# A change to a kernel

A Trainium2 kernel in Tile. Each change is traced through the code before it is run; then its result is given, and at the end why.

## The inputs

From the reference program:

~~~python
D_MODEL = 1024
BATCH = 1
SEQ = 512
DEPTH = 1
DEC_BATCH = 8
DEC_SEQ = 1
PAST_LEN = 4096
PAGE_SIZE = 128
PLE_DIM = 256
GDN_HEADS = 8
GDN_DK = 64
GDN_DV = 64
GDN_WIDTH = GDN_HEADS * GDN_DV
GDN_QK_DIM = GDN_HEADS * GDN_DK
CONV_WIDTH = 4
CONV_DIM = 2 * GDN_QK_DIM + GDN_WIDTH
GDN_CHUNK = 64
MLA_HEADS = 8
MLA_NOPE = 64
MLA_ROPE = 32
MLA_VDIM = 64
MLA_QK = MLA_NOPE + MLA_ROPE
MLA_WIDTH = MLA_HEADS * MLA_VDIM
Q_LORA = 384
KV_LORA = 256
ROPE_THETA = 10000.0
ATTN_SCALE = MLA_QK ** -0.5
Q_BLOCK = 128
MIX_WIDTH = GDN_WIDTH + MLA_WIDTH
D_FF = -(-8 * D_MODEL // (3 * 256)) * 256
IN_SPLITS = (CONV_DIM, CONV_DIM + GDN_HEADS, CONV_DIM + 2 * GDN_HEADS,
             CONV_DIM + 2 * GDN_HEADS + GDN_WIDTH,
             CONV_DIM + 2 * GDN_HEADS + GDN_WIDTH + Q_LORA)
IN_DIM = IN_SPLITS[-1] + KV_LORA + MLA_ROPE
EPS = 1e-6
kernel_name = 'hybrid_gdn_mla_parallel_heads_step'
~~~

The reference program's inputs, by name, type and shape:

~~~text
x_prompt: float32 [1, 512, 1024]
x_sample: float32 [8, 1, 1024]
cache_ckv: float32 [1, 320, 128, 256]
cache_krope: float32 [1, 320, 128, 32]
state_gdn: float32 [1, 8, 8, 64, 64]
state_conv: float32 [1, 8, 3, 1536]
page_table: int32 [8, 32]
p_prompt: float32 [1, 1, 512, 256]
p_sample: float32 [1, 8, 1, 256]
g_attn: float32 [1, 1024]
w_in: float32 [1, 1024, 2736]
w_conv: float32 [1, 4, 1536]
gdn_a_log: float32 [1, 8]
gdn_dt_bias: float32 [1, 8]
g_gdn_out: float32 [1, 64]
g_q_a: float32 [1, 384]
w_q_b: float32 [1, 384, 768]
g_q_nope: float32 [1, 64]
g_q_rope: float32 [1, 32]
g_kv_a: float32 [1, 256]
g_k_rope: float32 [1, 32]
w_kv_b: float32 [1, 256, 1024]
g_k_nope: float32 [1, 64]
w_o: float32 [1, 1024, 1024]
g_ffn: float32 [1, 1024]
w_ffn_gate: float32 [1, 1024, 2816]
w_ffn_up: float32 [1, 1024, 2816]
w_ffn_down: float32 [1, 2816, 1024]
g_ple: float32 [1, 1024]
w_ple_gate: float32 [1, 1024, 1024]
w_ple_proj: float32 [1, 256, 1024]
~~~

## The kernel

This version passes the check below. Parts that the changes do not touch are left out, as marked.

~~~python
import numpy as np
from contextlib import ExitStack
import concourse.bass as bass
import concourse.tile as tile
from concourse import mybir
F32 = mybir.dt.float32
F32R = mybir.dt.float32r
I32 = mybir.dt.int32
AF = mybir.ActivationFunctionType
ALU = mybir.AluOpType
AX = mybir.AxisListType
PSUM = bass.MemoryType.PSUM
DRAM = bass.MemoryType.DRAM
P = 128
TC = dict(schedule_with_timeline_sim=True)
D = 1024
SEQ = 512
NB = 8
NT = SEQ + NB
HN = NT // 2
H = 8
DFF = 2816
CONV = 1536
EPS = 1e-6
SCALE = 96 ** -0.5
NEG = -1.0e30
NTL = 33
C_ID, C_MI, C_MS, C_CM = 0, 128, 192, 256
C_COS, C_SIN, C_TRI, C_BLK = 384, 464, 544, 672
C_SEL, C_Z, C_PM, C_MB, C_BO, C_BD, C_PAD, C_S2 = 800, 808, 936, 937, 945, 1073, 1077, 1078
C_W = C_S2 + 512
# ... lines 32 to 59 left out
def kern(tc, I, O, dbg=None, stop=99):
# ... lines 61 to 63 left out
    def pool(name, bufs=1, space=None, side=None):
        kw = dict(name=name, bufs=bufs)
        if side is not None:
            kw["side"] = side
        if space is not None:
            kw["space"] = space
        return tc.tile_pool(**kw)
    def debug(name, ap):
        if dbg is not None:
            dbg(name, ap)
    def f(t):
        return t.bitcast(F32)
    def bc(ap, n):
        ap = ap.unsqueeze(ap.ndim)
        return ap.to_broadcast(list(ap.shape[:-1]) + [n])
# ... lines 79 to 84 left out
        for _ in range(3):
# ... lines 86 to 94 left out
    def load_w(wp, src, k, n, name, bufs_raw=3, tag="w", bufs=2):
        raw = wp.tile([P, k, n], F32, tag=tag + "raw", name=name + "_r", bufs=bufs_raw)
        nc.sync.dma_start(raw, src.rearrange("(k p) n -> p k n", p=P))
        return split_w(wp, raw, k, n, name, tag, bufs)
    def split_w(wp, raw, k, n, name, tag="w", bufs=2):
        hi = wp.tile([P, k, n], F32R, tag=tag + "hi", name=name + "_h", bufs=bufs)
        lo = wp.tile([P, k, n], F32R, tag=tag + "lo", name=name + "_l", bufs=bufs)
        sc.activation(hi, raw, AF.Copy)
        gp.tensor_tensor(out=lo, in0=raw, in1=f(hi), op=ALU.subtract)
        return hi, lo
# ... lines 105 to 111 left out
    def mm2(name):
        return ps_mm.tile([P, 2, 512], F32, tag="mm", name=name)
    def psc(name):
        return ps_c.tile([P, 512], F32, tag="psc", name=name)
    def pss(name):
        return ps_s.tile([P, 512], F32, tag="pss", name=name)
    def psf(q, name):
        return ps_f[q].tile([P, 512], F32, tag=f"psf{q}", name=name)
# ... lines 120 to 123 left out
    kq = stp.tile([P, 2, 4, NT], F32, name="kq")
    oTm = stp.tile([P, 4, NT], F32, name="oTm")
# ... lines 126 to 128 left out
    k_nat = midp.tile([P, 4, 512], F32, name="k_nat")
    v_nat = midp.tile([P, 4, 512], F32, name="v_nat")
    ss_k = midp.tile([P, 4, 8], F32, name="ss_k")
    ss_q = midp.tile([P, 4, 8], F32, name="ss_q")
    ctail = midp.tile([P, 12, 11], F32, name="ctail")
    ysm = midp.tile([P, 12, 8], F32, name="ysm")
    px = ExitStack()
    xp = px.enter_context(pool("xp", side="right"))
    xh = xp.tile([P, 8, NT], F32R, name="xh")
    xl = xp.tile([P, 8, NT], F32R, name="xl")
    rb = xp.tile([P, NT], F32, name="rb")
    rin = xp.tile([P, 5], F32, name="rin")
    wkh = dcp.tile([P, 2, 2, 264], F32R, name="wkh")
    wkl = dcp.tile([P, 2, 2, 264], F32R, name="wkl")
    qah = dcp.tile([P, 2, 2, 8, 4], F32R, name="qah")
    qal = dcp.tile([P, 2, 2, 8, 4], F32R, name="qal")
    bd = dcp.tile([P, 8, 4, 8], F32, name="bd")
    s_new = dcp.tile([P, 8], F32, name="s_new")
    cnew = dcp.tile([NB, 256], F32, name="cnew")
    ab = dcp.tile([P, 5, 16], F32, name="ab")
    idx = dcp.tile([P, 64], I32, name="idx")
    xT_d = dram.tile([P, 8, NT], F32, name="xT_d")
    zs_d = dram.tile([P, 4, NT], F32, name="zs_d")
    q_d = dram.tile([P, 4, 8, 96], F32, name="q_d")
    k_d = dram.tile([P, 4, 8, 96], F32, name="k_d")
    v_d = dram.tile([P, 4, 8, 2, 64], F32, name="v_d")
# ... lines 155 to 157 left out
    natB = m0.tile([P, 5, 304], F32, name="natB")
    natA = m0.tile([P, 5, 384], F32, name="natA")
# ... lines 160 to 164 left out
    warm = keep.tile([P, 1], F32, name="warm")
    gp.memset(warm, 0.0)
    sc.activation(warm, warm, AF.Copy)
    cst = keep.tile([P, C_S2], F32, name="cst")
# ... lines 169 to 171 left out
    def load_x(t):
        xn.append(xq.tile([P, D], F32, tag="xn", name=f"xn{t}", bufs=5))
        src = I["x_prompt"][0, t * P:(t + 1) * P, :] if t < 4 else I["x_sample"].rearrange("b o d -> (b o) d")
        nc.sync.dma_start(xn[t] if t < 4 else xn[t][:NB], src)
    R_GF, R_GP, R_GQ, R_GO, R_WC = 0, 8, 16, 19, 20
    NR = R_WC + 48
    rows = nj.tile([NR, P], F32, name="rows")
    ga8 = nj.tile([8, P], F32, name="ga8")
    ga = keep.tile([P, 8], F32, name="ga")
# ... lines 181 to 187 left out
    for lab, n_ in (("B", 304), ("A", 384)):
        wAB[lab] = (nw.tile([P, 8, n_], F32R, name=f"w{lab}_h"), nw.tile([P, 8, n_], F32R, name=f"w{lab}_l"))
    def load_nat(lab, q):
        hi, lo = wAB[lab]
        n_ = hi.shape[-1]
        raw = nx.tile([P, 4, n_], F32, tag="wraw", name=f"w{lab}{q}_r", bufs=2)
# ... lines 194 to 215 left out
    cols = keep.tile([P, NR], F32, name="cols")
# ... lines 217 to 220 left out
    def wtap(i, j):
        return cols[:, R_WC + 12 * j + i:R_WC + 12 * j + i + 1]
    nc.sync.dma_start(cst[:, P:C_S2], I["cst"][:, P:C_S2])
    V_Q, V_KN, V_KR, V_KV, V_AL, V_DT = 0, 96, 160, 192, 448, 456
    vecs = keep.tile([P, 464], F32, name="vecs")
# ... lines 226 to 230 left out
    st = m0.tile([P, 3, 5], F32, name="st")
    st0 = m0.tile([P, 3, 5], F32, name="st0")
    st1 = m0.tile([P, 3, 5], F32, name="st1")
    rst = m0.tile([P, 3, 5], F32, name="rst")
    ve.memset(st, 1.0)
    ssx = m0.tile([P, 5], F32, name="ssx")
    r0 = m0.tile([P, 5], F32, name="r0")
    r1 = m0.tile([P, 5], F32, name="r1")
    ve.memset(ssx, 1.0)
    for t in range(5):
# ... lines 241 to 246 left out
        xg = nx.tile([P, 8, P], F32, tag="xg", name=f"xg{t}", bufs=1)[:, :, :m]
# ... lines 248 to 250 left out
        xr = nx.tile([P, 8, P], F32, tag="junk", name=f"xr{t}", bufs=2)[:, :, :m]
        ve.tensor_copy(xr, p3)
        nc.sync.dma_start(xT_d[:, :, ts_], xr)
    for lab in ("B", "A"):
        for t in range(5) if lab == "A" else ():
            m = P if t < 4 else NB
            junk = nj.tile([P, D], F32, tag="junk2", name=f"junk{t}", bufs=1)
# ... lines 258 to 261 left out
        for t in range(5):
# ... lines 263 to 270 left out
            for q, c0, c1 in parts:
                junk = nj.tile([P, 384], F32, tag="jk", name=f"jk{lab}{t}{q}", bufs=1)
                sc.activation(junk[:m, :c1 - c0], nat[:m, t, c0:c1], AF.Square, accum_out=st[:m, q, t:t + 1])
    prb = mm2("ps_rb")
    for t in range(5):
        n = P if t < 4 else NB
        dg = m0.tile([P, P], F32, tag="dg", name=f"dg{t}", bufs=1)
# ... lines 278 to 284 left out
    ptT = m0.tile([4, 64], I32, name="ptT")
    ptf = m0.tile([4, 64], F32, name="ptf")
# ... lines 287 to 292 left out
    wkT = mb.tile([P, 4, 256], F32, name="wkT")
    qs = mb.tile([NB, 8, 96], F32, name="qs")
    ks = mb.tile([NB, 8, 96], F32, name="ks")
    krn = mb.tile([P, 5, 32], F32, name="krn")
    def to_T(mp, src, K, name, g=None):
        hi = mp.tile([P, K, NT], F32R, name=name + "h")
        lo = mp.tile([P, K, NT], F32R, name=name + "l")
        def split(i_, k, sl):
            if g is None:
                sc.activation(hi[:, k, sl], i_, AF.Copy)
                ve.tensor_tensor(out=lo[:, k, sl], in0=i_, in1=f(hi)[:, k, sl], op=ALU.subtract)
            else:
                gk = cols[:, g + k:g + k + 1]
                sc.activation(hi[:, k, sl], i_, AF.Copy, scale=gk)
                ve.scalar_tensor_tensor(out=lo[:, k, sl], in0=i_, scalar=gk, in1=f(hi)[:, k, sl],
                                        op0=ALU.mult, op1=ALU.subtract)
# ... lines 309 to 321 left out
    def rope(mp, dst, src, t0, n, h, name, m=P):
        cc, ss = (cst[:m, c + 16 * t0:c + 16 * (t0 + n)].rearrange("p (t c) -> p t c", t=n).unsqueeze(2)
                  .to_broadcast([m, n, h, 16]) for c in (C_COS, C_SIN))
        ta, tb, td = (mp.tile([P, 4 * h, 16], F32, tag=f"rope{q}", name=f"{name}{q}", bufs=1)[:m, :n * h]
                      .rearrange("p (t h) c -> p t h c", t=n) for q in range(3))
        x1, x2 = src[:, :, :, 0:16], src[:, :, :, 16:32]
        ve.tensor_tensor(out=ta, in0=x1, in1=cc, op=ALU.mult)
        ve.tensor_tensor(out=tb, in0=x2, in1=ss, op=ALU.mult)
        ve.tensor_tensor(out=td, in0=x1, in1=ss, op=ALU.mult)
        ve.tensor_tensor(out=dst[:, :, :, 0:16], in0=ta, in1=tb, op=ALU.subtract)
        ve.tensor_tensor(out=ta, in0=x2, in1=cc, op=ALU.mult)
        ve.tensor_tensor(out=dst[:, :, :, 16:32], in0=td, in1=ta, op=ALU.add)
    def latent_norm(parts):
        for q, n_ in parts:
            for _ in range(2):
                ve.tensor_tensor(out=st[:, q, :], in0=st[:, q, :], in1=rin, op=ALU.mult)
            rsqrt(rst[:, q, :], st[:, q, :], 1.0 / n_, st0[:, q, :], st1[:, q, :])
            ve.tensor_tensor(out=rst[:, q, :], in0=rst[:, q, :], in1=rin, op=ALU.mult)
    def latent_heads():
# ... lines 341 to 362 left out
        wkc = mk.tile([P, 2, 512], F32, name="wkc")
        wv = mk.tile([P, 2, 512], F32, name="wv")
# ... lines 365 to 370 left out
        wvh, wvl = split_w(mk, wv, 2, 512, "wv", tag="wvs", bufs=1)
        cT = yield from to_T(mk, natB[:, :, 0:256], 2, "cT")
        for j2 in range(2):
            pq = psf(j2, f"ps_wkT{j2}")
# ... lines 375 to 380 left out
        rq = [mb.tile([P, 5, 8], F32, name=f"rq{q}") for q in range(4)]
# ... lines 382 to 384 left out
        for t in range(5):
# ... lines 386 to 395 left out
            kn = mk.tile([P, 8, 96], F32, tag="kn", name=f"kn{t}", bufs=4) if t < 4 else ks
            k3 = ps[:m].rearrange("p (h c) -> p h c", h=8)
            sq = mk.tile([P, 8, 64], F32, tag="sqk", name=f"sqk{t}", bufs=1)
# ... lines 399 to 401 left out
            if t < 4:
# ... lines 403 to 408 left out
                vs = mk.tile([P, 8, 2, 64], F32R, tag="vs", name=f"vs{t}", bufs=1)
# ... lines 410 to 426 left out
        def samples_q():
            st_ = [mq.tile([NB, 768], F32, tag="sq_", name=f"sq_{q}", bufs=1) for q in range(4)]
# ... lines 429 to 437 left out
            qgT = mq.tile([P, 4, 8], F32, name="qgT")
            ve.tensor_copy(qgT, pq[:, :32].rearrange("p (j b) -> p j b", j=4))
            yield
            qabs = mq.tile([P, 2, 2, 8, 4], F32, name="qabs")
# ... lines 442 to 461 left out
            qrT = mq.tile([P, 8, 8], F32, name="qrT")
# ... lines 463 to 471 left out
        for t in range(5):
            m = P if t < 4 else NB
            ve.tensor_scalar(out=natA[:m, t, :], in0=natA[:m, t, :], scalar1=rst[:m, 2, t:t + 1], scalar2=None,
                             op0=ALU.mult)
        qT = yield from to_T(mq, natA, 3, "qaT", R_GQ)
        for hf in range(2):
            w = load_w(mq, I["w_q_b"][0][:, hf * 384:(hf + 1) * 384], 3, 384, f"wqb{hf}", bufs_raw=1, tag="wq", bufs=1)
            qn = mq.tile([P, 4, 4, 96], F32, tag="qn", name=f"qn{hf}", bufs=2)
            qsh = qs[:, hf * 4:(hf + 1) * 4]
            for t in range(5):
                m = P if t < 4 else NB
                ts_ = slice(t * P, t * P + m)
                ps = psf(t % 2, f"ps_q{hf}{t}")
                for k in range(3):
                    for a, b in ((0, 0), (1, 0), (0, 1)):
                        te.matmul(ps[:m, :384], qT[a][:, k, ts_], w[b][:, k, :], start=k == 0 and a + b == 0,
                                  stop=k == 2 and b == 1)
                q3 = ps[:m, :384].rearrange("p (h c) -> p h c", h=4)
                sq = mq.tile([P, 4, 96], F32, tag="sqq", name=f"sqq{hf}{t}", bufs=1)
                sc.activation(sq[:m], q3, AF.Square)
                sc.activation(qn[:, t] if t < 4 else qsh, q3, AF.Copy)
                yield
                ve.tensor_reduce(out=rq[0][:m, t, 0:4], in_=sq[:m, :, 0:64], axis=AX.X, op=ALU.add)
                ve.tensor_reduce(out=rq[0][:m, t, 4:8], in_=sq[:m, :, 64:96], axis=AX.X, op=ALU.add)
            ve.tensor_scalar(out=rq[0][:, :, 4:8], in0=rq[0][:, :, 4:8], scalar1=2.0, scalar2=None, op0=ALU.mult)
            rsqrt(rq[1], rq[0], 1.0 / 64, rq[2], rq[3])
            yield
            for t in (4, 0, 1, 2, 3):
                m = P if t < 4 else NB
                x = qn[:, t] if t < 4 else qsh
                ve.tensor_tensor(out=x[:, :, 0:64], in0=x[:, :, 0:64], in1=bc(rq[1][:m, t, 0:4], 64), op=ALU.mult)
                ve.tensor_tensor(out=x[:, :, 64:96], in0=x[:, :, 64:96], in1=bc(rq[1][:m, t, 4:8], 32), op=ALU.mult)
                gp.tensor_tensor(out=x, in0=x, in1=vecs[:m, V_Q:V_Q + 96].unsqueeze(1).to_broadcast([m, 4, 96]),
                                 op=ALU.mult)
                yield
                if t == 4:
                    rope(mq, qsh[:, :, 64:96].unsqueeze(1), qsh[:, :, 64:96].unsqueeze(1), 4, 1, 4, f"rqs{hf}", NB)
                    if hf:
                        yield from samples_q()
            rope(mq, qn[:, :, :, 64:96], qn[:, :, :, 64:96], 0, 4, 4, f"rq{hf}")
            nc.sync.dma_start(q_d[:, :, hf * 4:(hf + 1) * 4, :], qn)
            yield
        pq_.close()
    pd_ = ExitStack()
    NRAW, NKR = 11, 11
    ckv_rows = I["cache_ckv"].rearrange("o n (r t) c -> (o n r) (t c)", t=4)
    kr_rows = I["cache_krope"].rearrange("o n (r t) c -> (o n r) (t c)", t=4)
    raws, krs, dpool = {}, {}, []
    released = [0]
    early = 2
    kr_early = dcp.tile([P, early, P], F32, name="kr_early")
    def gathers():
        n = early if not dpool else min(NB * 8, NRAW + max(early, released[0]))
        while len(raws) < n:
            G = len(raws)
            if G < early:
                raws[G] = oTm.rearrange("p j t -> p (j t)")[:, G * 1024:(G + 1) * 1024].rearrange("p (t c) -> p t c", t=4)
                krs[G] = kr_early[:, G, :]
            else:
                raws[G] = dpool[1].tile([P, 4, 256], F32, tag="raw", name=f"raw{G}", bufs=NRAW)
                krs[G] = dpool[1].tile([P, P], F32, tag="kr", name=f"kr{G}", bufs=NKR)
            off = bass.IndirectOffsetOnAxis(ap=idx[:, G:G + 1], axis=0)
            with tc.high_priority(1500):
                gp.indirect_dma_start(out=raws[G].rearrange("p t c -> p (t c)"), out_offset=None, in_=ckv_rows,
                                      in_offset=off)
                gp.indirect_dma_start(out=krs[G], out_offset=None, in_=kr_rows, in_offset=off)
    def after_heads():
        pm0.close()
        for q in range(2):
            dpool.append(pd_.enter_context(pool(f"d{q}")))
        dpool.append(pd_.enter_context(pool("d2", 2)))
        gathers()
    wk = px.enter_context(pool("wk", 2, side="right"))
    cv = px.enter_context(pool("cv", 2, side="right"))
    def load_win(i):
        c0 = i * P if i < 12 else CONV + 16 + (i - 12) * P
        return [load_w(wk, w_in[q * 512:(q + 1) * 512, c0:c0 + P], 4, P, f"win{i}{q}", bufs_raw=2, bufs=3) for q in range(2)]
    def project_qkv(tiles):
        conv = iter(())
        for i in tiles:
            w = load_win(i)
            ct = cv.tile([P, NT], F32, tag="ct", name=f"ct{i}")
            for hf in range(2):
                ps = psf(hf, f"ps_in{i}{hf}")
                for q in range(2):
                    for k in range(4):
                        for a, b in ((0, 0), (0, 1), (1, 0)):
                            te.matmul(ps[:, :HN], w[q][a][:, k, :], (xh, xl)[b][:, q * 4 + k, hf * HN:(hf + 1) * HN],
                                      start=q + k + a + b == 0, stop=q + k == 4 and a == 1)
                    if q:
                        sl = slice(hf * HN, (hf + 1) * HN)
                        ve.tensor_tensor(out=ct[:, sl], in0=ps[:, :HN], in1=rb[:, sl], op=ALU.mult)
                    next(conv, None)
                    yield
            for _ in conv:
                pass
            conv = convolve(i, ct, psf(0, f"ps_n{i}"))
        for _ in conv:
            yield
    def convolve(i, ct, pn):
        sc.activation(ctail[:, i, :], ct[:, NT - 11:NT], AF.Copy)
        y = cv.tile([P, SEQ], F32, tag="y", name=f"y{i}")
        sc.activation(y, ct[:, :SEQ], AF.Copy, scale=wtap(i, 3))
        for j in (2, 1, 0):
            s = 3 - j
            ve.scalar_tensor_tensor(out=y[:, s:], in0=ct[:, :SEQ - s], scalar=wtap(i, j), in1=y[:, s:],
                                    op0=ALU.mult, op1=ALU.add)
            if j == 1:
                yield
        th = cv.tile([P, NT], F32, tag="th", name=f"th{i}")[:, :SEQ]
        sc.activation(th, y, AF.Tanh)
        yield
        dst = kq[:, 1 - i // 4, i % 4, :SEQ] if i < 8 else y
        ve.scalar_tensor_tensor(out=dst, in0=th, scalar=1.0, in1=y, op0=ALU.add, op1=ALU.mult)
        for t in range(4):
            te.transpose(pn[:, t * P:(t + 1) * P], dst[:, t * P:(t + 1) * P], ident)
        pn4 = pn.rearrange("p (t c) -> p t c", t=4)
        j = i % 4
        if i >= 4:
            sc.activation((k_nat if i < 8 else v_nat)[:, :, j * P:(j + 1) * P], pn4, AF.Copy)
        if i < 8:
            sq = cv.tile([P, NT], F32, tag="th", name=f"sqn{i}")[:, :SEQ]
            sc.activation(sq, pn, AF.Square)
            yield
            ve.tensor_reduce(out=(ss_k if i >= 4 else ss_q)[:, :, 2 * j:2 * j + 2],
                             in_=sq.rearrange("p (t h c) -> p t h c", t=4, h=2), axis=AX.X, op=ALU.add)
        yield
    gathers()
    side = latent_heads()
    conv = iter(())
    for i in (4, 12, 5, 13, 6, 14, 7, 15):
        w = load_win(i)
        ps = mm2(f"ps_in{i}")
        for k in range(8):
            for a, b in ((0, 0), (0, 1), (1, 0)):
                for hf in range(2):
                    te.matmul(ps[:, hf, :HN], w[k // 4][a][:, k % 4, :], (xh, xl)[b][:, k, hf * HN:(hf + 1) * HN],
                              start=k == 0 and a + b == 0, stop=k == 7 and a == 1)
            next(side, None)
            next(conv, None)
        ct = cv.tile([P, NT], F32, tag="ct", name=f"ct{i}")
        ve.tensor_tensor(out=ct.rearrange("p (a n) -> p a n", a=2), in0=ps[:, :, :HN], in1=rb2, op=ALU.mult)
        if i < 12:
            conv = convolve(i, ct, psc(f"ps_n{i}"))
            continue
        th = cv.tile([P, NT], F32, tag="th", name=f"thz{i}")
        sc.activation(th, ct, AF.Tanh, scale=0.5)
        ve.scalar_tensor_tensor(out=th, in0=th, scalar=1.0, in1=ct, op0=ALU.add, op1=ALU.mult)
        nc.sync.dma_start(zs_d[:, i - 12, :], th)
    for _ in side:
        pass
    after_heads()
    d0 = dpool[0]
    pw = d0.tile([P, NTL, 32], F32, name="pw")
    ls = d0.tile([P, 4, 32], F32, name="ls")
    olT = d0.tile([P, 2, 8, NB], F32, name="olT")
    gp.memset(pw, 0.0)
    gp.memset(ls, 0.0)
    def prompt_heads():
        mh = mhp[0]
        for h in range(8):
            vv = mh.tile([P, 4, P], F32R, tag="vv", name=f"vv{h}")
            nc.sync.dma_start(f(vv), v_d[:, :, h].rearrange("p t a c -> p t (a c)"))
            parts = []
            for src, lab in ((q_d, "q"), (k_d, "k")):
                nat = mh.tile([P, 4, 96], F32, tag=lab + "n", name=f"{lab}n{h}", bufs=1)
                nc.sync.dma_start(nat, src[:, :, h, :])
                pk = psf(0, f"ps_{lab}T{h}")
                for t in range(4):
                    te.transpose(pk[:96, t * P:(t + 1) * P], nat[:, t, :], ident)
                hi = mh.tile([96, SEQ], F32R, tag=lab + "h", name=f"{lab}Th{h}", bufs=1)
                lo = mh.tile([96, SEQ], F32R, tag=lab + "l", name=f"{lab}Tl{h}", bufs=1)
                sc.activation(hi, pk[:96, :], AF.Copy)
                ve.tensor_tensor(out=lo, in0=pk[:96, :], in1=f(hi), op=ALU.subtract)
                parts.append((hi, lo))
                yield
            Q, K = parts
            off = (0, 512, 896, 1152)
            pth = mh.tile([P, 1280], F32R, tag="pth", name=f"pth{h}", bufs=1)
            ptl = mh.tile([P, 1280], F32R, tag="ptl", name=f"ptl{h}", bufs=1)
            for i in range(4):
                n_ = (i + 1) * P
                qs = slice(i * P, n_)
                s_ = psf(0, f"ps_sc{h}{i}")[:, :n_]
                te.matmul(s_, Q[0][:, qs], K[0][:, :n_], start=True, stop=False)
                te.matmul(s_, Q[0][:, qs], K[1][:, :n_], start=False, stop=False)
                te.matmul(s_, Q[1][:, qs], K[0][:, :n_], start=False, stop=True)
                ve.tensor_tensor(out=s_[:, qs], in0=s_[:, qs], in1=cst[:, C_CM:C_CM + P], op=ALU.add)
                mx = mh.tile([P, 3], F32, tag="mx", name=f"mx{h}{i}", bufs=4)
                ve.tensor_reduce(out=mx[:, 0:1], in_=s_, axis=AX.X, op=ALU.max)
                ve.tensor_scalar(out=mx[:, 0:1], in0=mx[:, 0:1], scalar1=-SCALE, scalar2=None, op0=ALU.mult)
                pe_ = mh.tile([P, SEQ], F32, tag="pe", name=f"pe{h}{i}")
                sc.activation(pe_[:, :n_], s_, AF.Exp, bias=mx[:, 0:1], scale=SCALE, accum_out=mx[:, 1:2])
                yield
                ve.reciprocal(mx[:, 2:3], mx[:, 1:2])
                sc.activation(pe_[:, :n_], pe_[:, :n_], AF.Copy, scale=mx[:, 2:3])
                pt = psf(0, f"ps_pT{h}{i}")
                for j in range(i + 1):
                    te.transpose(pt[:, j * P:(j + 1) * P], pe_[:, j * P:(j + 1) * P], ident)
                for j in range(i + 1):
                    o = slice(off[j] + (i - j) * P, off[j] + (i - j + 1) * P)
                    sc.activation(pth[:, o], pt[:, j * P:(j + 1) * P], AF.Copy)
                    ve.tensor_tensor(out=ptl[:, o], in0=pt[:, j * P:(j + 1) * P], in1=f(pth)[:, o], op=ALU.subtract)
                yield
            acc = psf(0, f"ps_o{h}")
            for j in range(4):
                w_ = SEQ - j * P
                for n2, b in enumerate((pth, ptl)):
                    te.matmul(acc[:, j * P:], vv[:, j, :], b[:, off[j]:off[j] + w_], start=j == 0 and n2 == 0,
                              stop=j == 3 and n2 == 1)
            e = (h % 2) * 64
            o_ = oTm[e:e + 64, h // 2, 0:SEQ]
            sc.activation(o_, acc[64:128, :], AF.Copy)
            ve.tensor_tensor(out=o_, in0=acc[0:64, :], in1=o_, op=ALU.add)
            yield
        if stop == 2:
            debug("oTm", oTm[:, :, 0:512])
    fac_d = dram.tile([48, SEQ], F32, name="fac_d")
    A_d = dram.tile([2, 64, 32, 32], F32, name="A_d")
    T_d = dram.tile([2, 64, 32, 32], F32, name="T_d")
    X_d = dram.tile([64, 32, 32], F32, name="X_d")
    ys_d = dram.tile([NB, 8, 3, 64], F32, name="ys_d")
    gb_d = dram.tile([NB, 8, 2], F32, name="gb_d")
    os_d = dram.tile([NB, 512], F32, name="os_d")
    rn_d = dram.tile([8, NT], F32, name="rn_d")
    def delta_rule():
        pg = ExitStack()
        g0 = pg.enter_context(pool("g0", side="right"))
        qkT = g0.tile([P, 4, 8, 64], F32, name="qkT")
        u12 = g0.tile([P, 4, 8, 32], F32, name="u12")
        egl = g0.tile([P, 4, 8], F32, name="egl")
        c2 = g0.tile([8, 512], F32, name="c2")
        nc.sync.dma_start(c2, I["cst"][0:8, C_S2:C_S2 + 512])
        pgc_ = ExitStack()
        gc_ = pgc_.enter_context(pool("gc_", side="right"))
        hist = gc_.tile([P, 12, 24], F32, name="hist")
        for q in range(3):
            scn = gc_.tile([24, 512], F32, tag="scn", name=f"scn{q}")
            nc.sync.dma_start(scn, I["state_conv"].rearrange("o b j c -> (o b j) c")[:, q * 512:(q + 1) * 512])
            ph = psf(1, f"ps_hist{q}")
            for i in range(4):
                te.transpose(ph[:, i * 24:(i + 1) * 24], scn[:, i * P:(i + 1) * P], ident[:24, :24])
            yield
            ve.tensor_copy(hist[:, q * 4:(q + 1) * 4], ph[:, :96].rearrange("p (i b) -> p i b", b=24))
        wc = cols[:, R_WC:NR].rearrange("p (j i) -> p j i", j=4)
        yh = gc_.tile([P, 12, 8], F32, tag="yh", name="yh")
        yt = gc_.tile([P, 12, 8], F32, tag="yt", name="yt")
        ve.tensor_tensor(out=yh, in0=ctail[:, :, 3:11], in1=bc(wc[:, 3, :], 8), op=ALU.mult)
        h4 = hist.rearrange("p i (b j) -> p i b j", j=3)
        for j in range(3):
            ve.tensor_tensor(out=yt, in0=h4[:, :, :, j], in1=bc(wc[:, j, :], 8), op=ALU.mult)
            ve.tensor_tensor(out=yh, in0=yh, in1=yt, op=ALU.add)
        sc.activation(yt, yh, AF.Tanh)
        ve.scalar_tensor_tensor(out=ysm, in0=yt, scalar=1.0, in1=yh, op0=ALU.add, op1=ALU.mult)
        for q in range(3):
            pc = psf(1, f"ps_ct{q}")
            for i in range(4):
                te.transpose(pc[:11, i * P:(i + 1) * P], ctail[:, q * 4 + i, :], ident)
            ctn = gc_.tile([11, 512], F32, tag="scn", name=f"ctn{q}")
            ve.tensor_copy(ctn, pc[:11, :])
            c_ = slice(q * 512, (q + 1) * 512)
            nc.sync.dma_start(O["conv_state_prompt"][0, 0, :, c_], ctn[0:3, :])
            nc.sync.dma_start(O["conv_state_sample"][0, :, 2, c_], ctn[3:11, :])
        nc.sync.dma_start(O["conv_state_sample"][0, :, 0:2, :], I["state_conv"][0, :, 1:3, :])
        pgc_.close()
        yield
        pg1 = ExitStack()
        g1 = pg1.enter_context(pool("g1", side="right"))
        def g5(name):
            return g1.tile([P, 5, 8], F32, name=name)
# ... lines 742 to 756 left out
        ea = g1.tile([P, 8], F32, name="ea")
# ... lines 758 to 763 left out
        gcl = g1.tile([P, 2, 4, 8], F32, name="gcl")
# ... lines 765 to 771 left out
        rkq, n0, n1 = (g1.tile([P, 2, 4, 8], F32, name=n) for n in ("rkq", "rkq0", "rkq1"))
        sskq = g1.tile([P, 2, 4, 8], F32, name="sskq")
# ... lines 774 to 777 left out
        fac = g1.tile([P, 4, 6, 8], F32, name="fac")
        eg = g1.tile([P, 4, 8], F32, name="eg")
        kd = g1.tile([P, 4, 8], F32, name="kd")
# ... lines 781 to 795 left out
        facT = g1.tile([48, SEQ], F32, tag="ysn", name="facT")
# ... lines 797 to 813 left out
        for t in range(4):
            db = g2.tile([P, 3, 8, 64], F32, tag="db", name=f"db{t}")
# ... lines 816 to 819 left out
            dd = g2.tile([P, 8, 64], F32, tag="dd", name=f"dd{t}")
# ... lines 821 to 824 left out
            ea_ = g2.tile([P, 8, 64], F32, tag="ea_", name=f"ea{t}")
            eq_ = g2.tile([P, 8, 64], F32, tag="eq_", name=f"eq{t}")
# ... lines 827 to 831 left out
            at = g2.tile([P, 8, 64], F32, tag="at", name=f"at{t}")
# ... lines 833 to 852 left out
        for j in range(4):
            bk = g2.tile([P, 3, 8, 64], F32, tag="db", name=f"bk{j}").rearrange("p a h c -> p a (h c)")[:, 0:2]
# ... lines 855 to 860 left out
        ysn = g1.tile([NB, 3, 8, 64], F32, name="ysn_s")
        sj = [g2.tile([P, 8, 64], F32, tag=q, name="sj" + q)[:NB] for q in ("dd", "ea_")]
        sn, sn0, sn1, srn = (g1.tile([NB, 2, 8], F32, name=n) for n in ("sn", "sn0", "sn1", "srn"))
# ... lines 864 to 878 left out
        gbn = g1.tile([NB, 8, 2], F32, name="gbn")
# ... lines 880 to 882 left out
        sqk = g0.tile([P, 2, 64], F32, name="sqk")
        sv = g0.tile([P, 32], F32, name="sv")
        sgb = g0.tile([P, 2], F32, name="sgb")
# ... lines 886 to 895 left out
        St = g3.tile([P, 64, 32], F32, name="St")
# ... lines 897 to 900 left out
        for _ in range(5):
            yield
        big = g3.tile([P, 64, 32], F32, name="big")
        sk = g3.tile([P, 32], F32, name="sk")
# ... lines 905 to 926 left out
        osn = g3.tile([NB, 512], F32, name="osn")
# ... lines 928 to 936 left out
        at_p = gi.tile([P, 32, 32], F32, name="at_p")
        tt_p = gi.tile([P, 32, 32], F32, name="tt_p")
# ... lines 939 to 942 left out
        for j in range(31):
            m, w_ = j + 1, 31 - j
            tmp = gi.tile([P, 256], F32, tag="tmp", name=f"inv{j}", bufs=1)
# ... lines 946 to 951 left out
        tt_x = gi.tile([64, 32, 32], F32, name="tt_x")
# ... lines 953 to 955 left out
        for _ in range(4):
# ... lines 957 to 961 left out
        tts = gs.tile([P, 4, 8, 64], F32, name="tts")
        xt = gb.tile([P, 4, 8, 32], F32, name="xt")
        yT = gb.tile([P, 4, 8, 32], F32, name="yT")
# ... lines 965 to 973 left out
        for _ in range(6):
# ... lines 975 to 1000 left out
        S = gr.tile([P, 4, P], F32, name="S")
        gp.memset(S, 0.0)
        for n in range(8):
# ... lines 1004 to 1006 left out
            if n:
# ... lines 1008 to 1010 left out
                r_ = gr.tile([P, 512], F32, tag="r", name=f"r{n}")
# ... lines 1012 to 1019 left out
            vn = gr.tile([P, 512], F32, tag="vn", name=f"vn{n}")
# ... lines 1021 to 1055 left out
        for j in range(4):
            sq = g4.tile([P, NT], F32, tag="sqo", name=f"sqo{j}")
# ... lines 1058 to 1062 left out
        no, no0, no1, rno = (g4.tile([P, 5, 8], F32, name=n) for n in ("no", "no0", "no1", "rno"))
# ... lines 1064 to 1067 left out
        rnT = g4.tile([8, NT], F32, name="rnT")
# ... lines 1069 to 1076 left out
        go_ = g4.tile([P, 1], F32, name="go_")
        ve.tensor_scalar(out=go_, in0=cols[:, R_GO:R_GO + 1], scalar1=0.5, scalar2=None, op0=ALU.mult)
        for j in range(4):
            yield
            rbo = g4.tile([P, NT], F32, tag="rbo", name=f"rbo{j}")
# ... lines 1082 to 1084 left out
            zs = g4.tile([P, NT], F32, tag="zs", name=f"zs{j}")
# ... lines 1086 to 1095 left out
    def v2(ap):
        return ap.rearrange("p (a n) -> p a n", a=2)
    def proj(name, w, K, mov, ps=None, by_half=False):
        ps = ps or mm2(name)
        o = [ps[hf][:, :HN] for hf in range(2)] if isinstance(ps, list) else [ps[:, hf, :HN] for hf in range(2)]
        for g in ((0,), (1,)) if by_half else ((0, 1),):
            for k in range(K):
                for a, b in ((0, 0), (0, 1), (1, 0)):
                    for hf in g:
                        te.matmul(o[hf], w[a][:, k, :], mov[b][:, k, hf * HN:(hf + 1) * HN],
                                  start=k == 0 and (a, b) == (0, 0), stop=k == K - 1 and a == 1)
        return ps
    def split_mixers():
        ew = pew.enter_context(pool("ew", 2, side="right"))
        eo = po_.enter_context(pool("eo", side="right"))
        wv = eo.tile([P, 2, 512], F32, name="wv2")
        for k in range(2):
            nc.sync.dma_start(wv[:, k, :].rearrange("p (h c) -> p h c", h=8),
                              I["w_kv_b"][0].rearrange("(k p) (h c) -> p k h c", p=P, c=P)[:, k, :, 64:128])
        tail_t["wv"] = wv
        ah = eo.tile([P, 8, NT], F32R, name="ah")
        al = eo.tile([P, 8, NT], F32R, name="al")
        tail_t.update(ew=ew, eo=eo, ah=ah, al=al)
        for k in range(8):
            n_ = NT if k < 4 else SEQ
            sc.activation(ah[:, k, :n_], hT[k][:, :n_], AF.Copy)
            gp.tensor_tensor(out=al[:, k, :n_], in0=hT[k][:, :n_], in1=f(ah)[:, k, :n_], op=ALU.subtract)
            yield
    def project_delta():
        ew, ah, al = (tail_t[q] for q in ("ew", "ah", "al"))
        eo = tail_t["eo"]
        for i in range(8):
            w = load_w(ew, I["w_o"][0][0:512, i * P:(i + 1) * P], 4, P, f"wog{i}", bufs=3)
            ps = [psf(hf, f"ps_wog{i}{hf}") for hf in range(2)]
            for k in range(4):
                for a, b in ((0, 0), (0, 1), (1, 0)):
                    for hf in range(2):
                        te.matmul(ps[hf][:, :HN], w[a][:, k, :], (ah, al)[b][:, k, hf * HN:(hf + 1) * HN],
                                  start=k == 0 and a + b == 0, stop=k == 3 and a == 1)
            xr = eo.tile([P, NT], F32, tag="xr", name=f"xres{i}", bufs=2)
            nc.sync.dma_start(xr, xT_d[:, i, :])
            for hf in range(2):
                ve.tensor_tensor(out=v2(hT[i])[:, hf], in0=ps[hf][:, :HN], in1=v2(xr)[:, hf], op=ALU.add)
            yield
    d2 = dpool[2]
    dr = pd_.enter_context(pool("dr", 2))
    def rotary(b, srp):
        for g0_, n_ in ((0, 3), (3, 3), (6, 2)):
            pr_ = pss(f"ps_kr{b}{g0_}")
            for g in range(n_):
                te.transpose(pr_[:, g * P:(g + 1) * P], krs[b * 8 + g0_ + g], ident)
            krT = dr.tile([P, 3 * P], F32, tag="krT", name=f"krT{b}{g0_}", bufs=1)
            sc.activation(krT[:, :n_ * P], pr_[:, :n_ * P], AF.Copy)
            yield
            for g in range(n_):
                te.matmul(pr_[:, 384 + g * 32:416 + g * 32], krT[:, g * P:(g + 1) * P],
                          bd[:, b].rearrange("p j h -> p (j h)"), start=True, stop=True)
            ve.tensor_copy(srp[:, g0_ * 4:(g0_ + n_) * 4, :],
                           pr_[:, 384:384 + n_ * 32].rearrange("p (j h) -> p j h", h=8))
            yield
    def key_norms(b, q, S_, ssq):
        t8 = slice(q * 8, q * 8 + 8)
        rs, r0, r1 = (dr.tile([P, 8, 8], F32, tag=f"rs{a}", name=f"rs{b}{q}{a}") for a in range(3))
        rsqrt(rs, ssq[:, t8], 1.0 / 64, r0, r1, ve if q == 3 else gp)
        (ve if q == 3 else gp).tensor_tensor(out=S_[:, t8], in0=S_[:, t8], in1=rs, op=ALU.mult)
    def softmax_pv(b, S_, srp):
        ve.tensor_tensor(out=S_[:, 0:32], in0=S_[:, 0:32], in1=srp, op=ALU.add)
        ve.tensor_scalar(out=S_[:, 32, :], in0=s_new, scalar1=cst[:, C_MB + b:C_MB + b + 1], scalar2=None, op0=ALU.add)
        m8 = dr.tile([P, 8], F32, tag="m8", name=f"m8{b}")
        ve.tensor_reduce(out=m8, in_=S_.rearrange("p t h -> p h t"), axis=AX.X, op=ALU.max)
        yield
        pm = pss(f"ps_m{b}")
        te.transpose(pm[:8, :P], m8, ident)
        mx = dr.tile([8, 1], F32, tag="mx8", name=f"mx{b}")
        ve.tensor_reduce(out=mx, in_=pm[:8, :P], axis=AX.X, op=ALU.max)
        d8 = dr.tile([8, 8], F32, tag="d8", name=f"d8{b}")
        ve.tensor_scalar(out=d8, in0=ident[:8, :8], scalar1=mx, scalar2=None, op0=ALU.mult)
        yield
        te.matmul(pm[:, P:P + 8], ones[:8, :], d8, start=True, stop=True)
        ve.tensor_tensor(out=S_, in0=S_, in1=pm[:, P:P + 8].unsqueeze(1).to_broadcast([P, NTL, 8]), op=ALU.subtract)
        yield
        sc.activation(pw[:, :, 0:8], S_, AF.Exp, scale=SCALE)
        ve.tensor_reduce(out=ls[:, 0, 0:8], in_=pw[:, :, 0:8].rearrange("p t h -> p h t"), axis=AX.X, op=ALU.add)
        ve.tensor_copy(ls[:, 1:4, 0:8], ls[:, 0:1, 0:8].to_broadcast([P, 3, 8]))
        yield
        acc = pss(f"ps_pv{b}")
        for i in range(NTL):
            c = i % 4
            o = acc[32 * c:32 * c + 32, 0:256]
            if i < 32:
                te.matmul(o, pw[:, i, :], raws[b * 8 + i // 4][:, i % 4, :], start=i < 4, stop=0 < i - 28 < 4,
                          tile_position=(0, 32 * c))
            else:
                te.matmul(o, pw[:8, 32, :], cnew, start=False, stop=True, tile_position=(0, 0))
            if i % 8 == 7:
                released[0] = b * 8 + i // 4 + 1
                yield
        asb = dr.tile([P, 256], F32, tag="asb", name=f"asb{b}", bufs=1)
        sc.activation(asb, acc[:, 0:256], AF.Copy)
        yield
        po = pss(f"ps_l{b}")
        te.matmul(po[:, 0:1], ls.rearrange("p a h -> p (a h)"), ones[:, 0:1], start=True, stop=True)
        rl = dr.tile([P, 1], F32, tag="rl", name=f"rl{b}")
        ve.tensor_tensor(out=rl, in0=po[:, 0:1], in1=cst[:, C_PAD:C_PAD + 1], op=ALU.add)
        ve.reciprocal(rl, rl)
        sl = dr.tile([P, 8], F32, tag="sl", name=f"sl{b}")
        ve.tensor_scalar(out=sl, in0=cst[:, C_SEL:C_SEL + 8], scalar1=rl, scalar2=None, op0=ALU.mult)
        yield
        for k in range(2):
            te.matmul(po[:, 8 + k * 8:16 + k * 8], asb[:, k * P:(k + 1) * P], sl, start=True, stop=True)
        ve.tensor_copy(olT[:, :, :, b], po[:, 8:24].rearrange("p (k h) -> p k h", k=2))
        yield
    def latents_T(n):
        raw = raws[n // 2]
        pt = psc(f"ps_cT{n}")
        for s in range(2):
            for k in range(2):
                te.transpose(pt[:, (s * 2 + k) * P:(s * 2 + k + 1) * P],
                             raw[:, (n % 2) * 2 + s, k * P:(k + 1) * P], ident)
        hi = d2.tile([P, 4, P], F32R, tag="cth", name=f"cth{n}")
        lo = d2.tile([P, 4, P], F32R, tag="ctl", name=f"ctl{n}")
        p4 = pt.rearrange("p (a c) -> p a c", a=4)
        sc.activation(hi, p4, AF.Copy)
        ve.tensor_tensor(out=lo, in0=p4, in1=f(hi), op=ALU.subtract)
        return hi, lo
    pmh = ExitStack()
    mhp = []
    def mixers():
        yield from project_qkv((0, 1, 2, 3, 8, 9, 10, 11))
        px.close()
        mhp.append(pmh.enter_context(pool("mh", 2, side="right")))
        two = [[delta_rule(), 0.6, 0.0], [prompt_heads(), 0.4, 0.0]]
        while two:
            for g in list(two):
                g[2] += g[1]
                while g[2] >= 1.0:
                    g[2] -= 1.0
                    if next(g[0], two) is two:
                        two.remove(g)
                        break
            yield
        pmh.close()
        mid.close()
        yield from split_mixers()
    filler = mixers() if stop != 4 else iter(())
    soft = iter(())
    pace = 0.0
    cur = None
    for n in range(NB * 16):
        b, i0 = n // 16, (n % 16) * 2
        if i0 == 0:
            c0 = 0 if b % 2 == 0 else 4
            q0 = 0 if b % 2 == 0 else 260
            qo = 0 if b % 2 == 0 else 256
            wo = 4 if b % 2 == 0 else 0
            ve.tensor_copy(wkh[:, :, :, q0:q0 + 4], f(qah)[:, :, :, b, :])
            ve.tensor_copy(wkl[:, :, :, q0:q0 + 4], f(qal)[:, :, :, b, :])
            ssq = d2.tile([P, 32, 8], F32, tag="ssq", name=f"ssq{b}")
            S_ = d2.tile([P, NTL, 8], F32, tag="S_", name=f"S{b}")
            srp = d2.tile([P, 32, 8], F32, tag="srp", name=f"srp{b}")
        gathers()
        if cur is None:
            cur = latents_T(0)
        nxt = latents_T(n + 1) if n + 1 < NB * 16 else None
        if i0 == 0:
            rot = rotary(b, srp)
        for s in range(2):
            i = i0 + s
            pk = mm2(f"ps_K{b}{i}")
            for k in range(2):
                for x, y in ((cur[0], wkh), (cur[0], wkl), (cur[1], wkh)):
                    for hf in range(2):
                        te.matmul(pk[:, hf, :260], x[:, s * 2 + k, :], y[:, k, hf, c0:c0 + 260],
                                  start=k == 0 and x is cur[0] and y is wkh, stop=k == 1 and x is cur[1])
            sq = d2.tile([P, 2, 256], F32, tag="sqk", name=f"sqk{b}{i}")
            sc.activation(sq, pk[:, :, wo:wo + 256], AF.Square)
            sc.activation(S_[:, i, :].rearrange("p (f h) -> p f h", f=2), pk[:, :, qo:qo + 4], AF.Copy)
            ve.tensor_reduce(out=ssq[:, i, :], in_=sq.rearrange("p f (h c) -> p (f h) c", h=4), axis=AX.X, op=ALU.add)
            if i % 8 == 7:
                key_norms(b, i // 8, S_, ssq)
            if i >= 24:
                next(rot, None)
            else:
                next(soft, None)
            pace += 1.1
            while pace >= 1.0:
                next(filler, None)
                pace -= 1.0
        cur = nxt
        if i0 == 30:
            for _ in soft:
                pass
            for _ in rot:
                pass
            soft = softmax_pv(b, S_, srp)
    for _ in filler:
        pass
    for _ in project_delta():
        next(soft, None)
        next(soft, None)
    for _ in soft:
        pass
    ew, ah, al, wv = (tail_t[q] for q in ("ew", "ah", "al", "wv"))
    pov = pss("ps_ov")
    for h in range(8):
        j, e = h // 2, h % 2
        for k in range(2):
            te.matmul(pov[e * 64:(e + 1) * 64, j * 8:(j + 1) * 8], wv[:, k, h * 64:(h + 1) * 64], olT[:, k, h, :],
                      start=k == 0, stop=k == 1)
    ovs = d0.tile([P, 4, NB], F32, name="ovs")
    ve.tensor_copy(ovs, pov[:, :32].rearrange("p (j b) -> p j b", j=4))
    ve.tensor_copy(ah[:, 4:8, SEQ:NT], ovs)
    ve.tensor_tensor(out=al[:, 4:8, SEQ:NT], in0=ovs, in1=f(ah)[:, 4:8, SEQ:NT], op=ALU.subtract)
    if stop == 4:
        debug("oTs", ovs)
    pd_.close()
    pdc.close()
    pt_s = ExitStack()
    e0 = pt_s.enter_context(pool("e0"))
    uh = e0.tile([P, 8, NT], F32R, name="uh")
    ul = e0.tile([P, 8, NT], F32R, name="ul")
    rr, sa = kq[:, 0, 0, :], kq[:, 0, 1, :]
    ex = pt_s.enter_context(pool("ex", 2))
    def norm_input(i, g, hi, lo, first):
        sq = ex.tile([P, NT], F32, tag="sq", name=f"sq{g}{i}")
        if first:
            sc.activation(sa, hT[i], AF.Square)
        else:
            sc.activation(sq, hT[i], AF.Square)
            (ve if i == 7 else gp).tensor_tensor(out=sa, in0=sa, in1=sq, op=ALU.add)
        gk = cols[:, g + i:g + i + 1]
        sc.activation(hi[:, i, :], hT[i], AF.Copy, scale=gk)
        ve.scalar_tensor_tensor(out=lo[:, i, :], in0=hT[i], scalar=gk, in1=f(hi)[:, i, :],
                                op0=ALU.mult, op1=ALU.subtract)
    def norm_scale(name):
        ps = psc("ps_" + name)
        n5, n0, n1 = (ex.tile([P, 5], F32, tag=f"n5{q}", name=f"{name}{q}") for q in range(3))
        ve.memset(n0, 1.0)
        for t in range(5):
            m = P if t < 4 else NB
            te.matmul(ps[:m, t:t + 1], sa[:, t * P:t * P + m], ones[:, 0:1], start=True, stop=True)
        rsqrt(n5, [(n0[:, 0:4], ps[:, 0:4]), (n0[:NB, 4:5], ps[:NB, 4:5])], 1.0 / D, n0, n1)
        dg = kq[:, 0, 2, :SEQ].rearrange("p (t c) -> p t c", t=4)
        dl = kq[:NB, 0, 2, SEQ:]
        ve.tensor_tensor(out=dg, in0=ident.unsqueeze(1).to_broadcast([P, 4, P]), in1=bc(n5[:, 0:4], P), op=ALU.mult)
        ve.tensor_scalar(out=dl, in0=ident[:NB, :NB], scalar1=n5[:NB, 4:5], scalar2=None, op0=ALU.mult)
        pb = pss(f"ps_{name}b")
        te.matmul(pb, ones, kq[:, 0, 2, :SEQ], start=True, stop=True)
        te.matmul(ps[:, 8:16], ones[:NB, :], dl, start=True, stop=True)
# ... lines 1345 to 1368 left out
    fh = ef.tile([P, 22, NT], F32R, name="fh")
    fl = ef.tile([P, 22, NT], F32R, name="fl")
    for i in range(22):
# ... lines 1372 to 1376 left out
        gt = ex.tile([P, NT], F32, tag="gt", name=f"gt{i}")
        th = ex.tile([P, NT], F32, tag="th", name=f"tf{i}")
# ... lines 1379 to 1402 left out
    pe2 = el.tile([P, 5, 256], F32, name="pe2")
    nc.sync.dma_start(pe2[:, 0:4, :], I["p_prompt"][0, 0].rearrange("(t p) c -> p t c", p=P))
    nc.sync.dma_start(pe2[:NB, 4, :], I["p_sample"][0, :, 0, :])
    eh = el.tile([P, 2, NT], F32R, name="eh")
    eL = el.tile([P, 2, NT], F32R, name="eL")
# ... lines 1408 to 1417 left out
    for i in range(8):
# ... lines 1419 to 1431 left out
        gt = ex.tile([P, NT], F32, tag="gt", name=f"ggt{i}")
        th = ex.tile([P, NT], F32, tag="th", name=f"gth{i}")
        yo = el.tile([P, 4, P], F32, tag="yo", name=f"yo{i}", bufs=2)
        py = psc(f"ps_y{i}")
# ... lines 1436 to 1448 left out
        py = pss(f"ps_ys{i}")
        te.transpose(py[:NB, 0:P], gt[:, SEQ:NT], ident)
        yq = el.tile([NB, P], F32, tag="yq", name=f"yq{i}", bufs=2)
# ... lines 1452 to 1458 left out
_INS = ['x_prompt', 'x_sample', 'cache_ckv', 'cache_krope', 'state_gdn', 'state_conv', 'page_table', 'p_prompt',
# ... lines 1460 to 1462 left out
_OUTS = [('y_prompt', (1, 512, 1024)), ('y_sample', (8, 1, 1024)), ('ckv_prompt', (1, 1, 512, 256)),
# ... lines 1464 to 1466 left out
def kernel(**inputs):
    import concourse.bacc as _bacc
    from concourse.bass_utils import run_bass_kernel_spmd as _run
    nc = _bacc.Bacc("TRN2", target_bir_lowering=False, num_devices=1)
    arrays, ins, outs = {}, {}, {}
    for name in _INS:
        a = np.ascontiguousarray(inputs[name])
        arrays[f"in_{name}_dram"] = a
        ins[name] = nc.dram_tensor(f"in_{name}_dram", a.shape, mybir.dt.from_np(a.dtype), kind="ExternalInput").ap()
    a = constants()
    arrays["in_cst_dram"] = a
    ins["cst"] = nc.dram_tensor("in_cst_dram", a.shape, F32, kind="ExternalInput").ap()
    for i, (name, shape) in enumerate(_OUTS):
        outs[name] = nc.dram_tensor(f"out_{i}_dram", shape, F32, kind="ExternalOutput").ap()
# ... lines 1481 to 1485 left out
~~~

## The check

Each version is built for the chip and then run in the instruction-level simulator with its race detector on. The run must end, and the outputs must be finite and agree with the reference within bounds. A version can fail by a data race, a semaphore race, a deadlock, NaN or inf, wrong values, a read of memory that it has not written, or a refusal by the build. The simulator fills memory that was never written with NaN and refuses most reads of bytes that still belong to an earlier tile. Tile gives a tile its slot at its first write; tiles of one tag take their slots in the order in which the code first writes them, while other ready work may be reordered; a deadlock over slots is found when the kernel is built.

## Change 1, to the kernel above

~~~diff
--- before.py
+++ after.py
@@ -599,7 +599,7 @@
     gathers()
     side = latent_heads()
     conv = iter(())
-    for i in (4, 12, 5, 13, 6, 14, 7, 15):
+    for i in (4, 12, 5, 13, 6, 14, 7, 15, 0, 1):
         w = load_win(i)
         ps = mm2(f"ps_in{i}")
         for k in range(8):
@@ -612,12 +612,16 @@
         ct = cv.tile([P, NT], F32, tag="ct", name=f"ct{i}")
         ve.tensor_tensor(out=ct.rearrange("p (a n) -> p a n", a=2), in0=ps[:, :, :HN], in1=rb2, op=ALU.mult)
         if i < 12:
+            for _ in conv:
+                pass
             conv = convolve(i, ct, psc(f"ps_n{i}"))
             continue
         th = cv.tile([P, NT], F32, tag="th", name=f"thz{i}")
         sc.activation(th, ct, AF.Tanh, scale=0.5)
         ve.scalar_tensor_tensor(out=th, in0=th, scalar=1.0, in1=ct, op0=ALU.add, op1=ALU.mult)
         nc.sync.dma_start(zs_d[:, i - 12, :], th)
+    for _ in conv:
+        pass
     for _ in side:
         pass
     after_heads()
@@ -1221,7 +1225,7 @@
     pmh = ExitStack()
     mhp = []
     def mixers():
-        yield from project_qkv((0, 1, 2, 3, 8, 9, 10, 11))
+        yield from project_qkv((2, 3, 8, 9, 10, 11))
         px.close()
         mhp.append(pmh.enter_context(pool("mh", 2, side="right")))
         two = [[delta_rule(), 0.6, 0.0], [prompt_heads(), 0.4, 0.0]]
~~~

### Trace

1. The diff, hunk by hunk.
 - Hunk 1: the early loop's tuple gains tiles 0 and 1. They touch `w_in` columns 0:256, PSUM tags `mm` and `psc`, pool `wk` (tag `w`), pool `cv` (`ct`, `y`, `th`), `ctail[:, 0:2]`, `kq[:, 1, 0:2, :SEQ]` and `ss_q[:, :, 0:4]`.
 - Hunk 2: `for _ in conv: pass` before each new `convolve`, and again after the loop.
 - Hunk 3: `project_qkv` loses tiles 0 and 1, so the filler `mixers()` runs shorter.

2. Same arithmetic for tiles 0 and 1? `load_win(0)` takes c0=0 and `load_win(1)` takes c0=128, as before. The `mm` tile is [P,2,512] and each half uses HN=260 columns, 1040 B of a 2 KiB bank. Over eight k and three splits, start falls on k=0 with (0,0) and stop on k=7 with a=1. `ct` is 520 wide, `rb2` is used as for tile 4, and DVE reads one PSUM input. The product equals the old `project_qkv` result.

3. Is every tile convolved exactly once? `convolve` for i<8 has four yields, so five `next` calls finish it.
 - Tile 4: its generator gets eight calls during tile 12, so it is done.
 - Tile 7: finished during tile 15.
 - Tile 0: nothing is left to drain, then convolve(0) is created. Tile 1's eight k trips finish it.
 - Tile 1: convolve(1) is created, and the new drain after the loop runs all of it.

 Without that drain, convolve(1) would be lost; it is there. Tiles 2, 3, 8..11 remain in `project_qkv`, so all twelve are covered.

4. Destinations: 1 - 0//4 = 1, so tiles 0 and 1 write `kq[:, 1, 0]` and `kq[:, 1, 1]`; tiles 4..7 write `kq[:, 0, ...]`. No printed line between the early loop and `delta_rule` writes `kq[:, 1]`. `ctail`, `ss_q` and `kq` live in pools opened before the loop and still open when `delta_rule` runs. `cols` and `ident` are already read by tile 4. The reads find written bytes.

5. `cv` slots, two per tag. Tile 15 takes `ct` and `th`; tile 0 takes `ct`; convolve(0) takes `y`, `th`, then `sqn` on `th`; tile 1 takes `ct` after that. Each wait is for an earlier tile whose last reader is already issued. In convolve(1) `th` and `sqn` do the same. `wk` holds w[0] and w[1] on three hi/lo slots: the third tile is free, and the fourth waits for the previous w[0], whose matmuls are already written. No cycle.

6. PSUM slots. `ps_n{i}` is first written by the transposes and last read by `sc.activation(sq, pn, AF.Square)` in the same segment, with no yield between. `side` now gets 80 interleaved calls instead of 64, so its later part, possibly `samples_q`, may meet convolve(0). The printed q loop uses only `psf`, which the early loop does not take. `samples_q`, `to_T` and the pools' buffer counts are partly left out; whether `samples_q` keeps a `psc` tile across a yield cannot be read. That stays an unproved risk.

7. The shorter filler moves `prompt_heads` earlier, and it writes `oTm`, which holds `raws[0]` and `raws[1]`. Does its first write now precede their last read in program order?
 - New `project_qkv`: 6×4 yields plus 3 for convolve(11) = 27 (before: 35).
 - A head takes 11 `next` calls, the eleventh writing `o_`. At 0.4 per round that is round 28, thus filler call 27+28 = 55 (before: 63).
 - The filler advances 1.1 per s step, so call 55 comes at about step 50, n=24.
 - `softmax_pv(0)` is created at the end of n=15, step 32. Its fifth call runs i=0..7, which read `raws[0]` and `raws[1]`, at step 37, when about 40 filler calls have run. `latents_T` reads them at n≤3.

 The reads precede the write by about 13 steps, and Tile orders the write-after-read. Order holds.

8. `px.close()` also comes earlier. Everything using `xh`, `xl`, `rb`, `wk` and `cv` is still written before it: tiles 0 and 1 before `after_heads()`, the other six before the close. `gathers` depends on `released` from `softmax_pv` alone, unchanged. If `mixers` ends early, `next(filler, None)` is harmless. `q_d`, `k_d` and `v_d` are written by the drained `side` before `prompt_heads` reads them.

9. Weighing: no certain fault appears. The riskiest access is the earlier `oTm` write over the early gathered rows, closed by the `softmax_pv` line reading `raws[b * 8 + i // 4]` at step 37, ahead of step 50. What remains is the unseen PSUM use in `samples_q`, which could make a slot deadlock. The forecast is a pass.

Verdict before the run: it passes the check (chance of passing: 83 in 100).

### Result

The version passed the check. It also gave the right result on a Trainium2 chip.

## Why change 1 passed

A near version read memory that it had not written, or went out of bounds:

~~~text
RuntimeError: Attempt to read data for sbuf tensor ctail_90 (id: 12) accessed memory that's partially uninitialized
~~~

From that version to this one:

~~~diff
--- before.py
+++ after.py
@@ -600,5 +600,5 @@
     side = latent_heads()
     conv = iter(())
-    for i in (4,12,5,13,6,14,7,15,0,1,2,3):
+    for i in (4, 12, 5, 13, 6, 14, 7, 15, 0, 1):
         w = load_win(i)
         ps = mm2(f"ps_in{i}")
@@ -613,4 +613,6 @@
         ve.tensor_tensor(out=ct.rearrange("p (a n) -> p a n", a=2), in0=ps[:, :, :HN], in1=rb2, op=ALU.mult)
         if i < 12:
+            for _ in conv:
+                pass
             conv = convolve(i, ct, psc(f"ps_n{i}"))
             continue
@@ -619,4 +621,6 @@
         ve.scalar_tensor_tensor(out=th, in0=th, scalar=1.0, in1=ct, op0=ALU.add, op1=ALU.mult)
         nc.sync.dma_start(zs_d[:, i - 12, :], th)
+    for _ in conv:
+        pass
     for _ in side:
         pass
@@ -1222,5 +1226,5 @@
     mhp = []
     def mixers():
-        yield from project_qkv((8,9,10,11))
+        yield from project_qkv((2, 3, 8, 9, 10, 11))
         px.close()
         mhp.append(pmh.enter_context(pool("mh", 2, side="right")))
~~~

The weak place is the hand-over of the last convolution. `convolve` is a generator: nothing in it runs, not even `sc.activation(ctail[:, i, :], ct[:, NT - 11:NT], AF.Copy)`, until it is advanced. In the early loop a tile's generator is advanced by the next tile's eight `next(conv, None)` calls; for i < 8 its four yields need five.

In the kernel before the change the tuple ended in 15. That tile makes no generator, and its trips finished `convolve(7, ...)`. Now the tuple ends in 1, so only `for _ in conv: pass` after the loop runs `convolve(1, ...)`.

The near version ended its tuple in 3 without that loop, and its `project_qkv((8,9,10,11))` left tile 3 out. Tiles 0, 1 and 2 were finished by their successors; `ctail[:, 3, :]` had no writer. The message names `ctail` as partially uninitialized. The reader is likely `in0=ctail[:, :, 3:11]` in `delta_rule`, which spans all twelve tiles; the message does not name the instruction. `kq[:, 1, 3, :SEQ]` and `ss_q[:, :, 6:8]` also lacked these writes.

The deciding rule, that an unadvanced generator emits nothing, comes from the code. The ban on reading unwritten memory comes from the check and the message.

The trace in hindsight. The forecast was right. Step 3 decided it: it counted five calls against eight, saw that nothing follows `convolve(1)`, and named the drain after the loop as what keeps it from being lost, which is the near version's fault. Step 4 completed it by matching destinations and readers.

One sentence of step 4 is too wide: it says that no printed line between the early loop and `delta_rule` writes `kq[:, 1]`, but `project_qkv` still convolves tiles 2 and 3 there and writes `kq[:, 1, 2:4, :SEQ]`. Apart from the drain, which runs `convolve(1, ...)` and so makes tile 1's own write, no printed line there writes the part that matters, `kq[:, 1, 0:2, :SEQ]`, so the step's conclusion stands.

Step 9 called the earlier `oTm` write the riskiest access; step 7's counts for it (27 yields, call 55, step 50 against step 37) recount correctly. Step 6 left `samples_q` open because its lines are left out. The build, the simulator run and the chip run settle that doubt for this version: no slot deadlock arose.

To carry over. When work is moved into a loop where each iteration advances the generator left by the one before, check which lines advance the last generator after the loop, and that every index is still handled in exactly one place.
